# A change to a kernel

A Trainium2 kernel in raw Bass. Each change is traced through the code before it is run; then its result is given, and at the end why.

## The inputs

From the reference program:

~~~python
D_MODEL = 2048
BATCH = 1
SEQ = 256
DEPTH = 2
MIX_WIDTH = 2048
CONV_WIDTH = 1024
CONV_KERNEL = 31
MOBA_HEADS = 8
MOBA_HEAD_DIM = 128
MOBA_WIDTH = MOBA_HEADS * MOBA_HEAD_DIM
MOBA_BLOCK = 256
MOBA_TOPK = 3
MOBA_QCHUNK = 32
EVEN_IN = 3 * CONV_WIDTH + 4 * MOBA_WIDTH
DSA_HEADS = 16
DSA_HEAD_DIM = 128
DSA_WIDTH = DSA_HEADS * DSA_HEAD_DIM
Q_LORA = 512
KV_LORA = 256
IDX_HEADS = 16
IDX_DIM = 64
DSA_TOPK_MAX = 256
DSA_QCHUNK = 128
ODD_IN = Q_LORA + KV_LORA + IDX_DIM + IDX_HEADS + DSA_WIDTH
N_EVEN = (DEPTH + 1) // 2
N_ODD = DEPTH // 2
EPS = 1e-6
DEPTH_2 = 1
CHUNK = 64
GDN_HEAD_DIM = 128
GDN_WIDTH = D_MODEL // 2
GDN_HEADS = GDN_WIDTH // GDN_HEAD_DIM
SC_WIDTH = D_MODEL - GDN_WIDTH
GDN_CONV = 4
SC_CONV = 3
FFN_CONV = 3
N_MEM = 256
XATTN_HEADS = 4
XATTN_HEAD_DIM = D_MODEL // XATTN_HEADS
D_FF = ((8 * D_MODEL // 3 + 255) // 256) * 256
N_MIX_IN = 4 * GDN_WIDTH + 2 * GDN_HEADS + 3 * SC_WIDTH
_drawn_inputs = setup_inputs
def setup_inputs(seed=0):
    out = dict(first_inputs(seed))
    for name, value in second_inputs(seed + 1).items():
        if name != "x":
            out[name + "_2"] = value
    return out
def setup_inputs(seed=0):
    import zlib
    import numpy as np
    out = dict(_drawn_inputs(seed))
    spreads = {}
    factors = {'even_norm': 7.387,
     'even_b_glu': 8.0,
     'even_b_dw': 5.939,
     'even_conv_ln_g': 8.0,
     'even_conv_ln_b': 8.0,
     'even_b_pw': 6.928,
     'odd_norm': 4.069,
     'odd_q_norm': 5.566,
     'odd_kv_norm': 8.0,
     'odd_ik_ln_g': 5.506,
     'odd_ik_ln_b': 6.53,
     'mix_norm_2': 3.703,
     'gdn_out_norm_2': 34.821,
     'xattn_norm_2': 8.0,
     'mem_norm_2': 8.0,
     'ffn_norm_2': 21.149,
     'final_norm_2': 7.853}
    for name, (base, spread) in spreads.items():
        noise = np.random.default_rng([zlib.crc32(name.encode()), seed]).standard_normal(out[name].shape)
        drawn = base * np.exp(spread * noise) if base else spread * noise
        out[name] = jnp.asarray(drawn.astype(out[name].dtype))
    for name, factor in factors.items():
        out[name] = (out[name] * factor).astype(out[name].dtype)
    return out
~~~

## The kernel

This version passes the check below. Parts that the changes do not touch are left out, as marked.

~~~python
from contextlib import ExitStack, contextmanager
import numpy as np
import concourse.bass as bass
from concourse import mybir
F32 = mybir.dt.float32
F32R = mybir.dt.float32r
ACT = mybir.ActivationFunctionType
ALU = mybir.AluOpType
AX_X = mybir.AxisListType.X
P = 128
T = 256
TT = T // P
# ... lines 13 to 27 left out
GH = 8
# ... lines 29 to 36 left out
FFN_PARTS = [(0, 16), (16, 16), (32, 12)]
# ... lines 38 to 66 left out
    for p, (_, tiles) in enumerate(FFN_PARTS):
# ... lines 68 to 71 left out
        g.n0, g.s0, g.c0, g.d0, g.f0, g.w0 = n, st, c, paired, f, w
# ... lines 73 to 82 left out
class Chain:
    def __init__(self, eng, sem):
        self.eng, self.sem, self.n, self.reg = eng, sem, 0, None
    def count(self):
        return self.n if self.reg is None else self.n + self.reg
    def link(self, ins):
        self.n += 1
        ins.then_inc(self.sem, 1)
        self.eng.wait_ge(self.sem, self.count())
    @contextmanager
    def loop(self, first, end, step):
        n0 = self.n
# ... lines 95 to 100 left out
def param_rows(a):
# ... lines 102 to 116 left out
    for t, table in enumerate(tables):
        r = 0
        for name, src in table:
            cols[name] = t * P + r
            loads.append((t, r, name, src))
# ... lines 122 to 124 left out
    return loads, cols, len(tables)
class Steps:
    def __init__(self):
        self.count, self.place, self.order = {}, {}, []
# ... lines 129 to 135 stand in the diff
        def put(eng, *names):
# ... lines 137 to 144 stand in the diff
            ("cross", c), ("t_t", a), ("cross", d), ("t_t", b), ("v_turn", a, b), ("cross2", c), ("join", a),
# ... lines 146 to 160 stand in the diff
            ("join_c", b), ("join2_c", a, b), ("t_t_c", c), ("uw_c", a), ("t_t_c", d), ("uw_c", b), ("join_c", c),
            ("o_copy", a), ("join_c", d), ("o_copy", b), ("join2_c", c, d), ("o_square", (0,)), ("uw_c", c),
            ("o_root", (0,)), ("uw_c", d), ("o_copy", c, d), ("o_square", (1,)), ("o_root", (1,)))
    def add(self, eng, name, *key):
        self.count[eng] = self.count.get(eng, 0) + 1
        self.place[name, key] = (eng, self.count[eng])
        self.order.append((eng, name, key))
    def of(self, eng, first=0):
        return [(name, key) for e, name, key in self.order if e == eng][first:]
def build(nc, a, out):
    S = segments()
# ... lines 172 to 175 left out
    def place(name, shape, dt=F32, off=None):
        size = int(np.prod(shape[1:])) * (2 if dt == mybir.dt.bfloat16 else 4)
        if off is None:
            off, at[0] = at[0], (at[0] + size + 31) // 32 * 32
        assert base + off + size <= nc.sbuf_usable_end, (name, base + off + size - nc.sbuf_usable_end)
        return nc.alloc_sbuf_tensor_at(name, shape, dt, offset=base + off)
    KB = 1024
# ... lines 183 to 200 left out
    ident = place("ident", [P, P])
# ... lines 202 to 215 left out
    SCR = at[0]
    at[0] += 8 * KB + 256
    AR = at[0]
# ... lines 219 to 262 left out
    qkv = place("qkv", [P, 3 * GH, T], off=AR)
# ... lines 264 to 266 left out
    chp = place("chp", [P, PAD + T], off=SCR)
    mat = {}
    for i, (name, n) in enumerate((("triu", P), ("neg_u", P), ("strict_u", P), ("neg_bd", P), ("neg_c", CHUNK), ("eye_c", CHUNK))):
        mat[name] = place(name, [P, n], off=SCR + 2048 + i * 512)
    sm = {}
    for i, (name, k) in enumerate((("abt", TT * 16), ("beta", TT * GH), ("lg", TT * GH), ("at", TT * GH), ("sp", TT * GH),
                                   ("gcum", TT * GH), ("eg", TT * GH), ("dl", TT * GH), ("bg", TT * GH), ("alog", GH), ("dtb", GH))):
# ... lines 274 to 286 stand in the diff
                     "vb": halves["LL"], "kd": halves["PP"], "kbg": halves["PP"], "u": halves["RA"], "vn": halves["RA"],
                     "wT": halves["MM"], "P2s": halves["PP"], "P4s": halves["QQ"], "Ms": halves["QQ"]}
            if t:
                tiles["eg"] = tiles["qd"] = halves["eg"]
            for name, (pair_, k) in {"LT": ("LL", 0), "L": ("LL", 1), "P2": ("PP", 0), "P2T": ("PP", 1), "P4": ("QQ", 0),
                                     "P4T": ("QQ", 1), "M": ("QQ", 0), "MT": ("QQ", 1), "T0": ("QQ", 0), "XJ": ("QQ", 1),
                                     "R": ("RA", 0), "Aoff": ("RA", 1), "P8T": ("EE", 0), "DT": ("EE", 1), "WT": ("EE", 0),
# ... lines 294 to 299 stand in the diff
    o_std = place("o_std", [P, 2, GH], off=SCR + 7488)
    memin = place("memin", [P, TT, D], off=AR)
    xv = place("xv", [P, TT, D], off=AR)
    xv_hi = place("xv_hi", [P, TT, WIDE], F32R, off=STAGE)
    xv_lo = place("xv_lo", [P, TT, D], F32R, off=AR)
    xk = place("xk", [P, KT, T], off=AR + 16 * KB)
    xpt = place("xpt", [P, 2, TT, T], F32R, off=SCR + 4 * KB)
# ... lines 307 to 321 left out
    for _, tiles in FFN_PARTS:
# ... lines 323 to 331 left out
    ps = [nc.alloc_psum_tensor(f"ps{i}", [P, 512], F32) for i in range(8)]
    acc = ps[0:ACC]
    names = ["params_loaded", "tables_loaded", "tables_turned", "x_loaded00", "x_loaded01", "x_loaded10", "x_loaded11", "gain_loaded", "first_loaded", "second_loaded", "first_hi", "first_lo", "consts_ready", "rows_turned", "params_ready",
             "hi_ready", "lo_ready", "acc_ready", "drained", "summed", "gated", "posted",
             "row_ready", "emptied", "squared", "gained", "totalled", "std_ready", "rstd_ready", "scaled_dve", "scaled_act", "turned",
             "scaled_one", "based", "half_std", "half_rstd", "ht_hi", "ht_ready", "tiles_read", "agate_read", "hhi_ready", "h_ready", "x_normed", "gain1_loaded", "gain_out_loaded",
             "conv_tap", "bg_ready", "conv_total", "conv_mean", "conv_centred", "conv_sq", "conv_var", "conv_std", "conv_normed", "conv_silu",
             "scores_ready", "masked", "max_ready", "exp_done", "p_ready", "pt_turned", "pt_ready",
# ... lines 340 to 346 stand in the diff
    ukv_loaded = [nc.alloc_semaphore(f"ukv_loaded{i}") for i in range(UKV)]
    loaded = [nc.alloc_semaphore(f"ring_loaded{i}") for i in range(RING)]
    seg_of_chunk = {g.c0 + j: (g, j) for g in order for j in range(g.chunks)}
# ... lines 350 to 374 left out
    def emptied(g, units, add=0):
# ... lines 376 to 418 left out
    def ffn_src(g, i, b):
        t0, _ = FFN_PARTS[int(g.name[-1])]
        return wview(a["w_ffn_up_2"][0], g)[:, :, bass.ds(i * 2 * P + b * D_FF + t0 * P, 2 * P)]
    steps = Steps()
    def after(eng, name, *key):
        e, n = steps.place[name, key]
        eng.wait_ge(sem["gdn_" + e], n)
# ... lines 426 to 440 left out
    def _(sp):
# ... lines 442 to 487 left out
    def _(pool):
        ch = Chain(pool, sem["pool_chain"])
# ... lines 490 to 492 left out
        ch.link(pool.affine_select(out=ident[:], in_=ident[:], compare_op=ALU.not_equal, fill=1.0, base=0,
                                   pattern=[[-1, P]], channel_multiplier=1))
# ... lines 495 to 513 left out
        pool.wait_ge(sem["acc_ready"], S["o_gate1"].n0 + 8)
# ... lines 515 to 517 left out
        pool.dma_start(gain1[:], a["final_norm"].unsqueeze(0).to_broadcast([P, D])).then_inc(sem["gain1_loaded"], 16)
        pool.wait_ge(sem["ht_ready"], KT * 3)
        def select(m, cols, pattern, base_, mult, fill=0.0, op=ALU.is_ge):
# ... lines 521 to 528 left out
        for name, base_, fill in (("triu", 0, 0.0), ("neg_u", 0, NEG), ("strict_u", -1, 0.0)):
# ... lines 530 to 532 left out
        for b in range(P // CHUNK):
            r = slice(b * CHUNK, (b + 1) * CHUNK)
            ch.link(pool.tensor_copy(mat["neg_c"][r], mat["neg_bd"][r, r]))
            ch.link(pool.tensor_copy(mat["eye_c"][r], ident[r, r]))
# ... lines 537 to 542 stand in the diff
            up = S[f"f_up{p}"]
            if p:
                down = S[f"f_down{p - 1}"]
                pool.wait_ge(sem["acc_ready"], down.n0 + down.units)
# ... lines 547 to 557 left out
        pool.wait_ge(sem["acc_ready"], last.n0 + last.units)
        pool.dma_start(gain_out[:], a["final_norm_2"].unsqueeze(0).to_broadcast([P, D])).then_inc(sem["gain_out_loaded"], 16)
# ... lines 560 to 565 left out
    def bank_x(t, hh):
        return ps[(2 + 2 * hh, 6 - 6 * hh)[t]]
    def bank_y(t, hh):
        return ps[(3 + 2 * hh, 7 - 6 * hh)[t]]
# ... lines 570 to 585 left out
    for norm_, g_ in BEHIND.items():
# ... lines 587 to 604 left out
    def _(pe):
        mm = nc.tensor.matmul
        def highs_first(g, n):
# ... lines 608 to 616 left out
            ins.then_inc(sem["acc_ready"], 1)
        def unit(g, j, n, i=None, rhs=None, tiles_ready=None, norm=None, read=None):
# ... lines 619 to 652 left out
            ins.then_inc(sem["acc_ready"], 1)
# ... lines 654 to 671 left out
        def wide_unit(g, j, cat, tiles_ready, act0, parts=range(TT), tile=None, piece=None):
# ... lines 673 to 697 left out
            if t == TT - 1 and piece in (None, 3):
                ins.then_inc(sem["acc_ready"], 1)
# ... lines 700 to 780 left out
        nc.tensor.transpose(ps[1][:, 0:GAIN], rows[0:GAIN, 0, :], ident[0:GAIN, 0:GAIN]).then_inc(sem["rows_turned"], 1)
        for _ in range(12):
# ... lines 783 to 954 left out
        tr = nc.tensor.transpose
        rows_ = [slice(b * CHUNK, (b + 1) * CHUNK) for b in range(P // CHUNK)]
        first, second = rows_
        def four(o, lhs, rhs):
            for i in range(4):
                ins = mm(o[:, i * P:(i + 1) * P], lhs(i), rhs(i), start=True, stop=True)
            return ins
# ... lines 962 to 977 left out
        def ab_turn():
# ... lines 979 to 982 left out
        def cumsum():
            pe.wait_ge(sem["masks_ready"], 1)
            after(pe, "log_decay")
            lg = sm["lg"]
            for t in range(TT):
                r = lg[:, t * GH:(t + 1) * GH]
                mm(ps[3][:, t * GH:(t + 1) * GH], mat["triu"][:], r, start=True, stop=True)
                ins = mm(ps[3][:, 16 + t * GH:16 + (t + 1) * GH], ones[:], r, start=True, stop=True)
            return ins
# ... lines 992 to 1010 stand in the diff
            after(pe, "a_t", t, hh)
            return chunks4(bank_x(t, hh), lambda i, r: gt[2 * t + hh]["AT"][r, i, r], eye)
        def pow2(t, hh):
            after(pe, "attn" if t else "low", t, hh)
            chunks4(bank_y(t, hh), small(t, hh, "LT"), small(t, hh, "L"), 0)
            return chunks4(bank_y(t, hh), small(t, hh, "L"), small(t, hh, "LT"), 1)
        def pow4(t, hh):
            after(pe, "pow2_c", t, hh)
            after(pe, "aoff", t, hh)
# ... lines 1020 to 1022 left out
        def pow8(t, hh):
# ... lines 1024 to 1082 left out
        def o_state(t, hh):
# ... lines 1084 to 1087 left out
            for i in range(4):
                o = bank_y(t, hh)[:, i * P:(i + 1) * P]
                if t:
                    mm(o, gt[2 * t + hh]["qd"][:, i, :], state[:, 4 * hh + i, :], start=True, stop=False)
                ins = mm(o, gt[2 * t + hh]["attnT"][:, i, :], gt[2 * t + hh]["vn"][:, i, :], start=not t, stop=True)
            if t:
                return ins
            return four(bank_x(t, hh), tile(t, hh, "kd"), tile(t, hh, "vn"))
        def o_turn(t):
            after(pe, "o_scale", t)
# ... lines 1098 to 1104 stand in the diff
        def go(name, *key):
            code[name](*key).then_inc(sem["gdn_pe"], 1)
        def gdn_beside(s0):
            def also(j):
                s = s0 + j
                if s == 2:
# ... lines 1111 to 1126 stand in the diff
            go(name, *key)
        wide_seg("g_out", tiles_ready=H_GROUPS["gdn"], first=1, norm=4)
        pe.wait_ge(sem["ht_ready"], KT * norm_at[4] + 12)
        seg("x_k", norm=4)
# ... lines 1131 to 1202 left out
    def _(act):
        af = nc.scalar.activation
# ... lines 1205 to 1209 left out
        def split(g, j, n, i=None):
# ... lines 1211 to 1213 left out
            if i is not None or n >= WHL:
                act.wait_ge(sem["acc_ready"], kn - WHL + 1)
# ... lines 1216 to 1222 left out
        def drain(g, n, i=None):
# ... lines 1224 to 1226 left out
            act.wait_ge(sem["acc_ready"], kn + 1)
# ... lines 1228 to 1287 left out
        def drain_to(n1):
            for n in range(st["drained"], n1):
                drain(seg_of_unit[n][0], n)
            st["drained"] = max(st["drained"], n1)
        def late_silu(i):
            act.wait_ge(sem["posted"], S["g_qkv"].s0 + 4 * i + 4)
            v = qkv[:, bass.ds(4 * i, 4), :].rearrange("p a t -> p (a t)")
            af(v, v, ACT.Silu).then_inc(sem["qkv_silu"], 1)
        def seg(name, late=None, unrolled=False, tail=None):
            g = S[name]
            straight = g.units % 4 != 0 or g.name == "o_small" or unrolled or g.per_chunk > 2 or g.gated
            for j in range(g.units if straight else 4):
                split_to(g.n0 + j + 1)
                drain_to(g.n0 + j + 1 - LAG)
# ... lines 1302 to 1315 left out
        def section(name, ahead=WHL):
            drain_to(S[name].n0)
            split_to(min(S[name].n0 + ahead, UNITS))
        def group_done(g, c, t):
            if t == 0:
                act.wait_ge(sem["row_ready"], g.w0 + c + 1)
            else:
                act.wait_ge(sem["acc_ready"], g.n0 + 4 * c + 4)
# ... lines 1324 to 1328 left out
        def square(tile, which, t, c):
            if st["squared"] >= 2:
                act.wait_ge(sem["squared"], st["squared"] - 1)
            af(dump[:, st["squared"] % 2, :], tile, ACT.Square, scale=D ** -0.5, accum_out=part[:, which, t, c:c + 1]).then_inc(sem["squared"], 1)
# ... lines 1333 to 1341 left out
        def wide_seg(name, beside):
            g = S[name]
            for j in range(g.units):
                split_to(g.n0 + j + 1)
                drain_to(g.n0 + j + 1 - LAG)
# ... lines 1347 to 1350 left out
        def deviation(count, which=0):
            act.wait_ge(sem["totalled"], count)
            af(root[:, which, :], root[:, which, :], ACT.Sqrt, bias=eps[:]).then_inc(sem["std_ready"], 1)
# ... lines 1354 to 1362 left out
        def root_of(t, based, std, which=0):
            act.wait_ge(sem["squared"], st["squared"])
            act.wait_ge(sem["based"], based)
            af(root[:, 0, t:t + 1], part[:, which, t, 3:4], ACT.Sqrt, bias=so_far[:, which, t:t + 1]).then_inc(sem[std], 1)
        def halved_rows(k, roots, free, source):
            act.wait_ge(sem["rstd_ready"], roots)
            scaled(k, source, 1, 4)
            act.wait_ge(sem["acc_ready"], free.n0 + free.units)
            for p in range(8):
                hi(k, p)
        def halved_norm(k, roots, based, g, then):
            drain_to(S[then].n0)
# ... lines 1375 to 1386 left out
        def norm(k, source, roots, free):
# ... lines 1388 to 1390 left out
            for c in range(5):
                if c < 4:
                    scaled(k, row_of(source, c), c)
                if c >= 1:
# ... lines 1395 to 1398 left out
                    if c == 1 and free is not None:
                        act.wait_ge(sem["acc_ready"], free.n0 + free.units)
# ... lines 1401 to 1458 left out
        drain_to(agate.n0 + 6)
# ... lines 1460 to 1462 left out
        drain_to(agate.n0 + 7)
        functions_to("e_agate", 6)
        def conv_round(q):
            act.wait_ge(sem["agate_read"], q + 1)
            h_round(H_GROUPS["conv"] + q, 1, lambda _: conv[:, 4 * q:4 * q + 4],
                    lambda _: act.wait_ge(sem["conv_silu"], 4 * q + 4), 4 * q)
        def qe_round(q):
            if q == 0:
                act.wait_ge(sem["acc_ready"], agate.n0 + 8)
                act.wait_ge(sem["o_drained"], HEADS)
            h_round(H_GROUPS["qe"] + q, 1, lambda _: qe[:, 4 * q:4 * q + 4], lambda _: None, CT + 4 * q)
        def ya_round(q):
            if q == 0:
                act.wait_ge(sem["acc_ready"], pw.n0 + 8)
            h_round(H_GROUPS["ya"] + q, 1, lambda _: ya[:, 4 * q:4 * q + 4],
                    lambda _: act.wait_ge(sem["posted"], pw.s0 + 4 * q + 4), 4 * q)
# ... lines 1479 to 1485 left out
        for j in range(3):
            split_to(e_out.n0 + j + 1)
            drain_to(pw.n0 + 6 + j)
# ... lines 1489 to 1494 left out
        drain_to(S["o_gate0"].n0)
# ... lines 1496 to 1520 left out
        drain_to(S["o_gate1"].n0 - 2)
        split_to(S["o_gate1"].n0 + 1)
        drain_to(S["o_gate1"].n0)
        seg("o_gate1", index_beside)
        split_to(S["o_q"].n0 + 2)
        drain_to(S["o_q"].n0 - 2)
# ... lines 1527 to 1529 left out
        drain_to(S["o_q"].n0)
# ... lines 1531 to 1549 left out
        drain_to(S["o_out"].n0 - 2)
        ukt_copy(V_AHEAD)
        vk_copy(V_AHEAD - 1)
        drain_to(S["o_out"].n0)
# ... lines 1554 to 1583 left out
        drain_to(S["g_qkv"].n0)
# ... lines 1585 to 1605 left out
        flat4 = lambda t: t[:].rearrange("p a t -> p (a t)")
        def ab_exp():
            act.wait_ge(sem["gdn_loaded"], 32)
# ... lines 1609 to 1614 left out
        def cum_exp():
# ... lines 1616 to 1618 left out
        def to_last_exp():
            after(act, "to_last")
            return af(sm["dl"][:], sm["dl"][:], ACT.Exp)
        def l2_square(s):
            if s >= 1:
                after(act, "l2_scale", s - 1)
            else:
                act.wait_ge(sem["qkv_silu"], 6)
                after(act, "ab_turn")
            return af(l2[:], qkv[:, 2 * s:2 * s + 2, :], ACT.Square)
# ... lines 1629 to 1637 stand in the diff
        def copier(step, bank_, name):
            def go(t, hh):
                after(act, step, t, hh)
                return af(flat4(gt[2 * t + hh][name]), bank_(t, hh)[:], ACT.Copy)
            return go
        def small_copier(step, name):
            def go(t, hh):
                after(act, step, t, hh)
                return af(flat4(gt[2 * t + hh][name]), bank_x(t, hh)[:, 0:4 * CHUNK], ACT.Copy)
# ... lines 1647 to 1650 left out
        def t_t_c(t, hh):
            after(act, "t_t", t, hh)
            g_, o = gt[2 * t + hh], bank_x(t, hh)
# ... lines 1654 to 1675 left out
        def o_square(t):
# ... lines 1677 to 1679 left out
            for hh in range(2):
                ins = af(bank_x(t, hh)[:], flat(o_tok[:, 4 * hh:4 * hh + 4, :]), ACT.Square)
            return ins
        def o_root(t):
# ... lines 1684 to 1690 stand in the diff
        def go(name, *key):
            code[name](*key).then_inc(sem["gdn_act"], 1)
        def gdn_beside(s0):
            def also(i, b):
# ... lines 1695 to 1697 left out
                if s in (6, 10, 11):
                    go({6: "ab_exp", 10: "cum_exp", 11: "to_last_exp"}[s])
                if 12 <= s <= 27:
                    go("l2_root" if s % 2 else "l2_square", (s - 12) // 2)
                if s == 31:
                    for hh in range(2):
                        go("decay", 0, hh)
            return also
# ... lines 1706 to 1715 stand in the diff
            if (name, key) == ("d_turn_c", (1, 1)):
                ysc_round(1)
            if (name, key) == ("join2_c", (0, 1)):
                roots_table()
            if (name, key) == ("uw_c", (1, 1)):
# ... lines 1721 to 1724 left out
        for q in range(2):
            after(act, "o_gate", 1)
            af(h_hi[:, 4 * q:4 * q + 4], qkv[:, 4 * q:4 * q + 4], ACT.Copy).then_inc(sem["hhi_ready"], 1)
# ... lines 1728 to 1749 left out
        for j in range(x_v.units):
            split_to(x_v.n0 + j + 1)
            drain_to(x_v.n0 + j + 1 - LAG)
# ... lines 1753 to 1794 left out
        for j in range(16):
# ... lines 1796 to 1798 left out
            drain_to(S["x_q"].n0 + j + 1 - LAG)
            heads_beside(j)
        def o_round(q):
            if q < 3:
                act.wait_ge(sem["tiles_read"], 3 + q + 1)
            else:
                act.wait_ge(sem["acc_ready"], S["x_q"].n0 + 16)
            act.wait_ge(sem["o_drained"], A_X + q + 1)
            af(h_hi[:, 4 * q:4 * q + 4], xk[:, 4 * q:4 * q + 4], ACT.Copy).then_inc(sem["hhi_ready"], 1)
        for q in range(3):
            split_to(S["x_out"].n0 + q + 1)
            query_round(12 + q)
            drain_to(S["x_q"].n0 + 14 + q)
# ... lines 1812 to 1823 left out
        for p in range(3):
# ... lines 1825 to 1836 left out
            for j in range(down.units):
                split_to(down.n0 + j + 1)
                drain_to(down.n0 + j + 1 - LAG)
# ... lines 1840 to 1858 left out
    def _(dve):
        ch = Chain(dve, sem["dve_chain"])
        tt, stt = nc.vector.tensor_tensor, nc.vector.scalar_tensor_tensor
# ... lines 1862 to 1864 left out
        def split(g, j, n, i=None):
# ... lines 1866 to 1868 left out
            if g.wide:
                size = g.kq * WIDE
                u0 = ((n - g.n0) % 2) * size
                tt(flat(wlo[slot])[:, 0:size], flat(ring[c % RING])[:, u0:u0 + size],
                   flat(whi[slot])[:, 0:size].bitcast(F32), ALU.subtract).then_inc(sem["lo_ready"], 1)
                return
            u0 = ((n - g.n0) % g.per_chunk) * P
            tt(wlo[slot][:, 0:g.kt, 0:m], chunk(c % RING, g)[:, :, u0:u0 + m],
               whi[slot][:, 0:g.kt, 0:m].bitcast(F32), ALU.subtract).then_inc(sem["lo_ready"], 1)
# ... lines 1878 to 1963 left out
        def add(g, c):
            for t in range(TT):
                if t == 0:
                    dve.wait_ge(sem["row_ready"], g.w0 + c + 1)
                else:
                    dve.wait_ge(sem["acc_ready"], g.n0 + 4 * c + 4)
                v = x[:, t, c * WIDE:(c + 1) * WIDE]
                tt(v, v, pair(g, c)[t][:], ALU.add).then_inc(sem["emptied"], 1)
# ... lines 1972 to 1985 left out
        def total(squared, which=0):
            dve.wait_ge(sem["squared"], squared)
            return nc.vector.tensor_reduce(root[:, which, :], part[:, which], AX_X, ALU.add)
        def inverse(count, rstd, which=0):
            dve.wait_ge(sem["std_ready"], count)
            return nc.vector.reciprocal(rstd[:], root[:, which, :])
        def lo(k, p):
            b = turned_tiles(k, p)
            for kk in range(2):
                alone = k in HALVED and p == 0
                dve.wait_ge(sem["ht_hi"], KT * norm_at[k] + 2 * p + (kk + 1 if alone else 2))
                stt(h_lo[:, 2 * b + kk, :], turned(k, p, kk), col(NORMS[k], 2 * b + kk),
                    h_hi[:, 2 * b + kk, :].bitcast(F32), ALU.mult, ALU.subtract).then_inc(sem["ht_ready"], 1)
# ... lines 1999 to 2008 left out
        def add_row(g, t):
            if t == 0:
                dve.wait_ge(sem["row_ready"], g.w0 + 4)
            else:
                dve.wait_ge(sem["acc_ready"], g.n0 + 16)
            v = x[:, t, 3 * WIDE:]
            tt(v, v, pair(g, 3)[t][:], ALU.add).then_inc(sem["emptied"], 1)
        def base(squared, which=0):
# ... lines 2017 to 2028 left out
        def halved_norm(k, roots, halves, g, then):
# ... lines 2030 to 2032 left out
            inverse_of(0, "half_std", halves).then_inc(sem["half_rstd"], 1)
            dve.wait_ge(sem["half_rstd"], halves)
# ... lines 2035 to 2069 left out
        def h_rest(group0, q, source, tile0=0):
            dve.wait_ge(sem["hhi_ready"], group0 + q + 1)
            t = slice(tile0 + 4 * q, tile0 + 4 * q + 4)
            tt(h_lo[:, t], source, h_hi[:, t].bitcast(F32),
               ALU.subtract).then_inc(sem["h_ready"], 1)
# ... lines 2075 to 2089 left out
        def start_squares(t, cols, scratch, slot, count):
            v = x[:, t, cols]
            stt(scratch, v, 1.0, v, ALU.mult, ALU.mult, accum_out=part[:, 0, t, slot:slot + 1]).then_inc(sem["squared"], count)
# ... lines 2093 to 2155 left out
        def e_heads_beside(u0):
            taps = conv_taps(220, 7)
            def also(i, b):
# ... lines 2159 to 2175 left out
                if u_ == 13:
# ... lines 2177 to 2179 left out
                    tt(conv[:], conv[:], mean, ALU.subtract).then_inc(sem["conv_centred"], 1)
# ... lines 2181 to 2207 left out
        def key_beside(i, b):
# ... lines 2209 to 2231 left out
            if 4 * i + b == 6:
                dve.wait_ge(sem["hhi_ready"], H_GROUPS["cq"] + 1)
                tt(cq_lo[:], cq[:], cq_hi[:].bitcast(F32), ALU.subtract).then_inc(sem["h_ready"], 1)
# ... lines 2235 to 2276 left out
        tt(h_lo[:, 0:QT], cq[:], h_hi[:, 0:QT].bitcast(F32), ALU.subtract).then_inc(sem["h_ready"], 1)
# ... lines 2278 to 2287 left out
        def gate_rest(q):
# ... lines 2289 to 2291 left out
            tt(lo_, gate[:, 4 * q:4 * q + 4], hi_.bitcast(F32), ALU.subtract).then_inc(sem["h_ready"], 1)
# ... lines 2293 to 2316 left out
        def two_norms(t, squared, std, rstd, count):
# ... lines 2318 to 2320 left out
            stt(so_far[:, 1, t:t + 1], first, EPS, so_far[:, 1, t:t + 1], ALU.mult, ALU.add).then_inc(sem["based"], 1)
# ... lines 2322 to 2349 left out
        all4 = lambda m: m[:].unsqueeze(1).to_broadcast([P, 4, P])
        b4 = lambda bank_: bank_[:].rearrange("p (h c) -> p h c", h=4)
# ... lines 2352 to 2354 left out
        def ab_copy():
            after(dve, "ab_turn")
            dve.wait_ge(sem["gdn_loaded"], 32)
            ch.link(nc.vector.tensor_copy(sm["abt"][:], ps[2][:, 0:32]))
            return tt(t3("at"), t3("abt")[:, :, GH:2 * GH], sm["dtb"][:].unsqueeze(1).to_broadcast([P, TT, GH]), ALU.add)
        def log_decay():
            after(dve, "ab_exp")
            ch.link(stt(sm["lg"][:], sm["at"][:], 0.0, sm["sp"][:], ALU.max, ALU.add))
            return stt(t3("lg"), t3("lg"), -1.0, sm["alog"][:].unsqueeze(1).to_broadcast([P, TT, GH]), ALU.mult, ALU.mult)
        def to_last():
            after(dve, "cum_exp")
            return tt(sm["dl"][:], ps[3][:, 16:32], sm["gcum"][:], ALU.subtract)
# ... lines 2367 to 2372 stand in the diff
            ch.link(nc.vector.reciprocal(r, r))
# ... lines 2374 to 2395 stand in the diff
            after(dve, "gram", t, hh)
            g_ = gt[2 * t + hh]
            ch.link(tt(g_["AT"][:], b4(bank_x(t, hh)), g_["DB"][:], ALU.mult))
            for r in rows_:
                ins = tt(g_["LT"][r], g_["AT"][r, :, r], mat["neg_c"][r].unsqueeze(1).to_broadcast([CHUNK, 4, CHUNK]), ALU.mult)
            return ins
        def attn(t, hh):
            after(dve, "gram", t, hh)
            g_ = gt[2 * t + hh]
            return tt(g_["attnT"][:], b4(query_bank(t, hh)), g_["dT"][:], ALU.mult)
        def low(t, hh):
            after(dve, "a_turn", t, hh)
            return tt(gt[2 * t + hh]["L"][:], s4(bank_x(t, hh)), all4c(mat["neg_c"]), ALU.mult)
        def aoff(t, hh):
            after(dve, "low", t, hh)
            g_ = gt[2 * t + hh]
            tt(g_["Aoff"][:], s4(bank_x(t, hh)), g_["L"][:], ALU.add)
            return tt(g_["R"][:], g_["L"][:], all4c(mat["eye_c"]), ALU.add)
        def inv(step):
            def go(t, hh):
                after(dve, step, t, hh)
                g_ = gt[2 * t + hh]
                return tt(g_["R"][:], g_["R"][:], s4(bank_y(t, hh)), ALU.add)
            return go
        def one_minus(t, hh):
            after(dve, "cross_c", t, hh)
            g_ = gt[2 * t + hh]
# ... lines 2423 to 2432 left out
        def w_sum(t, hh):
            after(dve, "w_t", t, hh)
            g_ = gt[2 * t + hh]
            return tt(g_["WT"][:], s4(bank_y(t, hh)), g_["IMT"][:], ALU.add)
        def v_new(t, hh):
            after(dve, "w_state", t, hh)
            g_ = gt[2 * t + hh]
# ... lines 2440 to 2448 left out
        def o_scale(t):
            after(dve, "o_root", t)
            r = o_std[:, t, :]
            ch.link(nc.vector.reciprocal(r, r))
            return tt(o_tok[:], o_tok[:], r.unsqueeze(2).to_broadcast([P, GH, P]), ALU.mult)
        def o_gate(t):
            dve.wait_ge(sem["gated"], S["g_z"].g0 + 8)
            after(dve, "o_turn", t)
            for hh in range(2):
# ... lines 2458 to 2464 stand in the diff
        def go(name, *key):
            code[name](*key).then_inc(sem["gdn_dve"], 1)
        def gdn_beside(s0):
            def also(i, b):
# ... lines 2469 to 2474 stand in the diff
                    for hh in range(2):
                        go("log_diff", 0, hh)
            return also
        dve.wait_ge(sem["x_normed"], 1)
        for t in range(TT):
            ch.link(nc.vector.tensor_scalar(x[:, t, :], x[:, t, :], tok_rstd1[:, t:t + 1], None, ALU.mult))
# ... lines 2481 to 2487 left out
        seg("g_b", gdn_beside(24), unrolled=True)
        post_to(S["g_b"].n0 + 6)
        for hh in range(2):
            go("beta_decay", 0, hh)
        post_to(S["g_b"].n0 + 7)
        dve.wait_ge(sem["acc_ready"], S["g_b"].n0 + 6)
        for hh in range(2):
# ... lines 2495 to 2506 stand in the diff
            if (name, key) == ("k_scale", (1, 1)):
                ysc_rest(1)
            if (name, key) == ("v_new", (1, 1)):
                split_to(S["g_out"].n0 + 1)
            if (name, key) == ("o_gate", (0,)):
                split_to(S["g_out"].n0 + 2)
        split_to(S["g_out"].n0 + 3)
        for q in range(2):
            dve.wait_ge(sem["hhi_ready"], H_GROUPS["gdn"] + q + 3)
            k = slice(4 * q, 4 * q + 4)
            tt(h_lo[:, k], qkv[:, k], h_hi[:, k].bitcast(F32), ALU.subtract).then_inc(sem["h_ready"], 1)
# ... lines 2518 to 2561 left out
        def query_rest(j):
            dve.wait_ge(sem["xq_rounded"], j + 1)
            tt(xq_lo[:, j % XT, :], xq[:, j % XT, :], xq_hi[:, j % XT, :].bitcast(F32), ALU.subtract).then_inc(sem["xq_split"], 1)
        def value_rest(h):
            dve.wait_ge(sem["xv_rounded"], h + 1)
            cols = slice(h * WIDE, (h + 1) * WIDE)
            tt(xv_lo[:, :, cols], xv[:, :, cols], xv_hi[:].bitcast(F32), ALU.subtract).then_inc(sem["xv_split"], 1)
        def xpt_rest(h):
            dve.wait_ge(sem["xpt_rounded"], h + 1)
            tt(flat(xpt[:, 1]), ps[4 + h % 2][:], flat(xpt[:, 0]).bitcast(F32), ALU.subtract).then_inc(sem["pt_ready"], 1)
# ... lines 2572 to 2627 left out
        def last_scaled(t):
            v = x[:, t, 3 * WIDE:]
            stt(v, v, tok_rstd[:, t:t + 1], gain_out[:, 3 * WIDE:], ALU.mult, ALU.mult).then_inc(sem["out_scaled_dve"], 1)
# ... lines 2631 to 2667 left out
~~~

## The check

Each version is built for the chip and then run in the instruction-level simulator with its race detector on. The run must end, and the outputs must be finite and agree with the reference within bounds. A version can fail by a data race, a semaphore race, a deadlock, NaN or inf, wrong values, a read of memory that it has not written, or a refusal by the build. The simulator fills memory that was never written with NaN and refuses most reads of bytes that still belong to an earlier tile.

## Change 1, to the kernel above

~~~diff
--- before.py
+++ after.py
@@ -129,7 +129,7 @@
         add = self.add
         add("pe", "ab_turn"), add("dve", "ab_copy"), add("act", "ab_exp"), add("dve", "log_decay")
         add("pe", "cumsum"), add("act", "cum_exp"), add("dve", "to_last"), add("act", "to_last_exp")
-        add("dve", "factors")
+        add("pe", "rows_turn"), add("dve", "factors"), add("dve", "rows_copy")
         for s in range(8):
             add("act", "l2_square", s), add("pe", "l2_sum", s), add("act", "l2_root", s), add("dve", "l2_scale", s)
         a, b, c, d = (0, 0), (0, 1), (1, 0), (1, 1)
@@ -137,8 +137,7 @@
             for name, *keys in names:
                 for key in keys:
                     add(eng, name, *key)
-        put("pe", ("log_rows", a, b), ("gram", a, b), ("log_rows", c), ("a_turn", a, b), ("log_rows", d), ("pow2", a, b),
-            ("gram", c), ("pow4", a), ("gram", d), ("pow4", b), ("a_turn", c), ("pow8", a), ("a_turn", d), ("pow8", b),
+        put("pe", ("gram", a, b), ("a_turn", a, b), ("gram", c), ("pow2", a, b), ("gram", d), ("pow4", a, b), ("a_turn", c), ("pow8", a), ("a_turn", d), ("pow8", b),
             ("pow2", c), ("inv8m", a), ("pow2", d), ("inv8m", b), ("pow4", c), ("d_turn", a), ("pow4", d), ("d_turn", b),
             ("k_turn", a, b), ("pow8", c), ("cross", a), ("pow8", d), ("cross", b), ("inv8m", c), ("cross2", a),
             ("inv8m", d), ("cross2", b), ("d_turn", c), ("w_t", a), ("d_turn", d), ("w_t", b), ("k_turn", c, d),
@@ -146,15 +145,15 @@
             ("cross2", d), ("join", b), ("w_t", c), ("join2", a), ("w_t", d), ("join2", b), ("v_turn", c, d),
             ("t_t", c), ("uw", a), ("t_t", d), ("uw", b), ("join", c), ("o_state", a), ("join", d), ("o_state", b),
             ("join2", c, d), ("uw", c, d), ("w_state", c, d), ("o_turn", (0,)), ("o_state", c, d), ("o_turn", (1,)))
-        put("dve", ("log_diff", a, b), ("beta_decay", a, b), ("a_t", a, b), ("attn", a, b), ("low", a, b),
-            ("log_diff", c), ("aoff", a), ("beta_decay", c), ("log_diff", d), ("aoff", b), ("beta_decay", d), ("a_t", c),
+        put("dve", ("log_diff", a, b), ("beta_decay", a, b), ("a_t", a, b), ("attn", a, b), ("log_diff", c, d), ("low", a, b),
+            ("aoff", a, b), ("beta_decay", c, d), ("a_t", c),
             ("inv2", a), ("a_t", d), ("inv2", b), ("low", c), ("attn", c), ("inv4", a), ("low", d), ("attn", d),
             ("inv4", b), ("aoff", c, d), ("inv8", a, b), ("qd", c), ("inv2", c), ("qd", d), ("inv2", d), ("k_scale", a, b),
             ("inv4", c), ("one_minus", a), ("inv4", d), ("one_minus", b), ("inv8", c, d), ("w_sum", a, b),
             ("k_scale", c, d), ("one_minus", c, d), ("v_scale", a, b), ("w_sum", c, d), ("v_scale", c, d),
             ("state", a, b), ("o_total", (0,)), ("o_scale", (0,)), ("v_new", c, d), ("o_gate", (0,)), ("o_total", (1,)),
             ("o_scale", (1,)), ("o_gate", (1,)))
-        put("act", ("decay", a, b), ("decay_q", c), ("decay", c), ("decay_q", d), ("pow2_c", a, b), ("decay", d),
+        put("act", ("decay", a, b), ("decay", c, d), ("pow2_c", a, b),
             ("pow4_c", a, b), ("pow8_c", a, b), ("pow2_c", c, d), ("pow4_c", c), ("d_turn_c", a), ("pow4_c", d), ("d_turn_c", b),
             ("pow8_c", c), ("cross_c", a), ("pow8_c", d), ("cross_c", b), ("cross2_c", a, b), ("d_turn_c", c, d),
             ("cross_c", c), ("t_t_c", a), ("cross_c", d), ("t_t_c", b), ("cross2_c", c), ("join_c", a), ("cross2_c", d),
@@ -274,13 +273,15 @@
         sm[name] = place("g_" + name, [P, k], off=SCR + 5696 + i * 128)
     assert S["g_out"].n0 % WHL == 0
     W_OFF = RING * 16 * KB
-    gt = []
+    gt, rows_in = [], []
     for t in range(TT):
         for hh in range(2):
             off = W_OFF + hh * WHL * 8 * KB + t * 16 * KB
             halves = {}
-            for i, name in enumerate(("dT", "AT", "LL", "PP", "QQ", "RA", "EE", "MM")):
-                halves[name] = place(f"g{t}{hh}_{name}", [P, 4, P], off=off + i * 2 * KB)
+            rows_in.append(place(f"g{t}{hh}_rows", [P, 2, 4, P], off=off))
+            halves["dT"], halves["AT"] = rows_in[-1][:, 0], rows_in[-1][:, 1]
+            for i, name in enumerate(("LL", "PP", "QQ", "RA", "EE", "MM")):
+                halves[name] = place(f"g{t}{hh}_{name}", [P, 4, P], off=off + (i + 2) * 2 * KB)
             if t:
                 halves["eg"] = place(f"g{t}{hh}_eg", [P, 4, P], off=H_OFF + hh * 2 * KB)
             tiles = {"dT": halves["dT"], "attnT": halves["dT"], "DB": halves["AT"], "AT": halves["AT"], "TTr": halves["AT"],
@@ -294,6 +295,9 @@
                                      "M2": ("MM", 0), "IMT": ("MM", 1)}.items():
                 tiles[name] = flat(halves[pair_][:])[:, 4 * k * CHUNK:4 * (k + 1) * CHUNK].rearrange("p (h c) -> p h c", c=CHUNK)
             gt.append(tiles)
+    row_tiles = [place("gcum_rows", [P, P], off=SCR + 5120), place("beta_rows", [P, P], off=SCR + 7552),
+                 place("eg_rows", [P, P], off=SCR + 1056)]
+    spread = nc.dram_tensor("gdn_spread", (3, TT * GH * P), F32, kind="Internal").ap()
     state = place("state", [P, GH, P], off=H_OFF + 4 * KB)
     l2 = place("l2", [P, 2, T], off=XSQ)
     o_tok = place("o_tok", [P, GH, P], off=XSQ)
@@ -340,7 +344,7 @@
              "o_ready", "o_drained", "out_scaled_dve", "out_scaled_act", "stored",
              "cq_sq", "cq_stat", "cq_std", "cq_normed", "ik_sq", "ik_var", "ik_std", "ckv_normed", "iw_turned", "iw_ready", "ik_normed", "ik_copied",
              "idx_ready", "relu_ready", "idx_added", "top_ready", "uk_turned", "ukt_ready", "vk_ready", "vk_drained",
-             "qkv_silu", "masks_ready", "gdn_pe", "gdn_act", "gdn_dve", "gdn_loaded",
+             "qkv_silu", "masks_ready", "gdn_pe", "gdn_act", "gdn_dve", "gdn_loaded", "rows_stored", "rows_spread0", "rows_spread1", "rows_spread2",
              "mem_loaded", "mem_scaled", "xv_rounded", "xv_split", "xpt_rounded", "xk_rounded", "xk_split", "xq_rounded", "xq_split", "ffn_silu", "ffn_prod", "act_ready",
              "act_chain", "dve_chain", "pool_chain"]
     sem = {n: nc.alloc_semaphore(n) for n in names}
@@ -537,6 +541,18 @@
         pool.dma_start(sm["alog"][:], a["gdn_a_log_2"].to_broadcast([P, GH])).then_inc(sem["gdn_loaded"], 16)
         pool.dma_start(sm["dtb"][:], a["gdn_dt_bias_2"].to_broadcast([P, GH])).then_inc(sem["gdn_loaded"], 16)
         pool.memset(ones[0:1, 0:1], 1.0).then_inc(sem["masks_ready"], 1)
+        after(pool, "rows_copy")
+        for which in range(3):
+            pool.dma_start(spread[which].rearrange("(r c) -> r c", c=P), row_tiles[which][0:TT * GH, :]).then_inc(sem["rows_stored"], 16)
+        pool.wait_ge(sem["rows_stored"], 3 * 16)
+        for q in range(2 * TT):
+            pool.wait_ge(sem["acc_ready"], S["g_b"].n0 + 5 + 2 * (q // 2))
+            pool.dma_start(rows_in[q][:].rearrange("p w h c -> p w (h c)"), spread[0:2, q * 4 * P:(q + 1) * 4 * P].unsqueeze(0).to_broadcast([P, 2, 4 * P]))\
+                .then_inc(sem[f"rows_spread{q // 2}"], 16)
+        pool.wait_ge(sem["acc_ready"], S["g_b"].n0 + 8)
+        for q in (2, 3):
+            pool.dma_start(gt[q]["eg"][:].rearrange("p h c -> p (h c)"), spread[2:3, q * 4 * P:(q + 1) * 4 * P].to_broadcast([P, 4 * P]))\
+                .then_inc(sem["rows_spread2"], 16)
         pool.wait_ge(sem["h_ready"], H_GROUPS["gdn"] + 4)
         pool.dma_start(memin[:], a["mem_2"][0].rearrange("(t p) d -> p t d", p=P)).then_inc(sem["mem_loaded"], 16)
         for p, (_, tiles) in enumerate(FFN_PARTS):
@@ -992,19 +1008,19 @@
         def l2_sum(s):
             after(pe, "l2_square", s)
             return mm(ps[4][:], ones[:], l2[:].rearrange("p a t -> p (a t)"), start=True, stop=True)
-        def log_rows(t, hh):
+        def rows_turn():
+            after(pe, "cum_exp")
+            for which, name in enumerate(("gcum", "beta", "eg")):
+                ins = tr(ps[2][0:TT * GH, which * P:(which + 1) * P], sm[name][:], ident[:])
+            return ins
+        def qk(which, t, hh):
+            return lambda i: qkv[:, which * GH + 4 * hh + i, t * P:(t + 1) * P]
+        def gram(t, hh):
             after(pe, "l2_scale", 7)
             if t:
                 after(pe, "attn", 0, 1)
                 if hh:
                     pe.wait_ge(sem["posted"], S["g_b"].s0 + 8)
-            one = lambda name: lambda i: sm[name][:, t * GH + 4 * hh + i:t * GH + 4 * hh + i + 1].to_broadcast([P, P])
-            four(bank_x(t, hh), one("lg"), lambda i: mat["triu"][:])
-            return four(bank_y(t, hh), one("beta"), lambda i: ident[:])
-        def qk(which, t, hh):
-            return lambda i: qkv[:, which * GH + 4 * hh + i, t * P:(t + 1) * P]
-        def gram(t, hh):
-            after(pe, "beta_decay" if t else "log_diff", t, hh)
             four(bank_x(t, hh), qk(1, t, hh), qk(1, t, hh))
             return four(query_bank(t, hh), qk(1, t, hh), qk(0, t, hh))
         def a_turn(t, hh):
@@ -1098,7 +1114,7 @@
             for hh in range(2):
                 ins = turn4(bank_y(t, hh), lambda i: o_tok[:, 4 * hh + i, :])
             return ins
-        code = dict(ab_turn=ab_turn, cumsum=cumsum, l2_sum=l2_sum, log_rows=log_rows, gram=gram, a_turn=a_turn,
+        code = dict(ab_turn=ab_turn, cumsum=cumsum, rows_turn=rows_turn, l2_sum=l2_sum, gram=gram, a_turn=a_turn,
                     pow2=pow2, pow4=pow4, pow8=pow8, inv8m=inv8m, d_turn=d_turn, k_turn=k_turn, cross=cross, cross2=cross2,
                     w_t=w_t, t_t=t_t, v_turn=v_turn, join=join, join2=join2, uw=uw, w_state=w_state, o_state=o_state,
                     o_turn=o_turn)
@@ -1111,16 +1127,18 @@
                     go("ab_turn")
                 if s == 6:
                     go("cumsum")
+                if s == 8:
+                    go("rows_turn")
                 if 10 <= s <= 24 and s % 2 == 0:
                     go("l2_sum", (s - 10) // 2)
-                if s in (28, 30):
+                if s == 29:
                     for hh in range(2):
-                        go({28: "log_rows", 30: "gram"}[s], 0, hh)
+                        go("gram", 0, hh)
             return also
         seg("g_ab")
         for i, name in enumerate(("g_z", "g_c", "g_h", "g_b")):
             seg(name, also=gdn_beside(8 * i))
-        for name, key in steps.of("pe", 14):
+        for name, key in steps.of("pe", 13):
             if (name, key) == ("o_turn", (1,)):
                 after(pe, "o_gate", 0)
                 wide_unit(S["g_out"], 0, h_cat, H_GROUPS["gdn"], None)
@@ -1629,9 +1647,6 @@
         def l2_root(s):
             after(act, "l2_sum", s)
             return af(l2[:].rearrange("p a t -> p (a t)"), ps[4][:], ACT.Sqrt, bias=eps[:])
-        def decay_q(t, hh):
-            after(act, "log_rows", t, hh)
-            return af(flat4(gt[2 * t + hh]["eg"]), bank_x(t, hh)[:], ACT.Exp)
         def decay(t, hh):
             after(act, "log_diff", t, hh)
             return af(gt[2 * t + hh]["dT"][:], gt[2 * t + hh]["dT"][:], ACT.Exp)
@@ -1684,7 +1699,7 @@
             after(act, "o_total", t)
             return af(o_std[:, t, :], o_std[:, t, :], ACT.Sqrt, bias=eps[:], scale=1.0 / P)
         code = dict(ab_exp=ab_exp, cum_exp=cum_exp, to_last_exp=to_last_exp, l2_square=l2_square, l2_root=l2_root,
-                    decay_q=decay_q, decay=decay, pow2_c=copier("pow2", bank_y, "P2s"), pow4_c=copier("pow4", bank_x, "P4s"),
+                    decay=decay, pow2_c=copier("pow2", bank_y, "P2s"), pow4_c=copier("pow4", bank_x, "P4s"),
                     pow8_c=small_copier("pow8", "P8T"), d_turn_c=small_copier("d_turn", "DT"),
                     cross_c=copier("cross", bank_x, "Ms"), cross2_c=small_copier("cross2", "M2"), t_t_c=t_t_c, join_c=join_c,
                     join2_c=join2_c, uw_c=uw_c, o_copy=o_copy, o_square=o_square, o_root=o_root)
@@ -1706,10 +1721,13 @@
         seg("g_ab")
         for i, name in enumerate(("g_z", "g_c", "g_h", "g_b")):
             seg(name, gdn_beside(8 * i), tail="g_z" if name == "g_c" else None)
+        drain_to(S["g_b"].n0 + 7)
+        for hh in range(2):
+            go("decay", 1, hh)
         drain_to(S["g_b"].n0 + 8)
         def ysc_round(q):
             af(h_hi[:, CT + 4 * q:CT + 4 * q + 4], ysc[:, 4 * q:4 * q + 4], ACT.Copy).then_inc(sem["hhi_ready"], 1)
-        for name, key in steps.of("act", 21):
+        for name, key in steps.of("act", 23):
             go(name, *key)
             if (name, key) == ("d_turn_c", (0, 1)):
                 ysc_round(0)
@@ -2367,6 +2385,11 @@
         def factors():
             after(dve, "to_last_exp")
             return tt(sm["bg"][:], sm["beta"][:], sm["eg"][:], ALU.mult)
+        def rows_copy():
+            after(dve, "rows_turn")
+            for which in range(3):
+                ins = nc.vector.tensor_copy(row_tiles[which][0:TT * GH, :], ps[2][0:TT * GH, which * P:(which + 1) * P])
+            return ins
         def l2_scale(s):
             after(dve, "l2_root", s)
             r = l2[:]
@@ -2374,22 +2397,19 @@
             v = qkv[:, 2 * s:2 * s + 2, :]
             return stt(v, v, (P ** -0.5) if s < 4 else 1.0, r, ALU.mult, ALU.mult)
         def log_diff(t, hh):
-            if t:
-                after(dve, "decay_q", t, hh)
-            else:
-                after(dve, "log_rows", t, hh)
+            dve.wait_ge(sem[f"rows_spread{t}"], 2 * 16)
             dve.wait_ge(sem["masks_ready"], 1)
+            g_ = gt[2 * t + hh]
             for i in range(4):
                 c = t * GH + 4 * hh + i
-                ins = stt(gt[2 * t + hh]["dT"][:, i, :], bank_x(t, hh)[:, i * P:(i + 1) * P], sm["gcum"][:, c:c + 1], mat["neg_u"][:],
-                          ALU.subtract, ALU.add)
-            return ins
+                stt(g_["dT"][:, i, :], g_["dT"][:, i, :], sm["gcum"][:, c:c + 1], mat["neg_u"][:], ALU.subtract, ALU.add)
+            return tt(g_["DB"][:], g_["DB"][:], all4(mat["strict_u"]), ALU.mult)
         def beta_decay(t, hh):
             after(dve, "decay", t, hh)
             g_ = gt[2 * t + hh]
-            ch.link(tt(g_["DB"][:], g_["dT"][:], all4(mat["strict_u"]), ALU.mult))
-            return tt(g_["DB"][:], g_["DB"][:], b4(bank_y(t, hh)), ALU.mult)
+            return tt(g_["DB"][:], g_["dT"][:], g_["DB"][:], ALU.mult)
         def qd(t, hh):
+            dve.wait_ge(sem["rows_spread2"], 2 * 16)
             g_ = gt[2 * t + hh]
             return tt(g_["qd"][:], qkv[:, 4 * hh:4 * hh + 4, t * P:(t + 1) * P], g_["eg"][:], ALU.mult)
         def a_t(t, hh):
@@ -2458,7 +2478,7 @@
                 v, cols = slice(4 * hh, 4 * hh + 4), slice(t * P, (t + 1) * P)
                 ins = stt(qkv[:, v, cols], b4(bank_y(t, hh)), col("gdn_out"), gz[:, v, cols], ALU.mult, ALU.mult)
             return ins
-        code = dict(ab_copy=ab_copy, log_decay=log_decay, to_last=to_last, factors=factors, l2_scale=l2_scale,
+        code = dict(ab_copy=ab_copy, log_decay=log_decay, to_last=to_last, factors=factors, rows_copy=rows_copy, l2_scale=l2_scale,
                     log_diff=log_diff, beta_decay=beta_decay, a_t=a_t, attn=attn, qd=qd, aoff=aoff, low=low, inv2=inv("pow4"), inv4=inv("pow8"),
                     inv8=inv("inv8m"), one_minus=one_minus, k_scale=k_scale, v_scale=v_scale, w_sum=w_sum, v_new=v_new,
                     state=state_step, o_total=o_total, o_scale=o_scale, o_gate=o_gate)
@@ -2469,6 +2489,8 @@
                 s = s0 + 4 * i + b
                 if s in (6, 7, 10, 12):
                     go({6: "ab_copy", 7: "log_decay", 10: "to_last", 12: "factors"}[s])
+                if s == 12:
+                    go("rows_copy")
                 if 13 <= s <= 27 and s % 2:
                     go("l2_scale", (s - 13) // 2)
                 if s == 31:
@@ -2495,12 +2517,14 @@
             go("a_t", 0, hh)
         for hh in range(2):
             go("attn", 0, hh)
+        for hh in range(2):
+            go("log_diff", 1, hh)
         def ysc_rest(q):
             dve.wait_ge(sem["hhi_ready"], H_GROUPS["gdn"] + q + 1)
             k = slice(CT + 4 * q, CT + 4 * q + 4)
             tt(h_lo[:, k], ysc[:, 4 * q:4 * q + 4], h_hi[:, k].bitcast(F32), ALU.subtract).then_inc(sem["h_ready"], 1)
         post_to(S["g_b"].n0 + 8)
-        for name, key in steps.of("dve", 20):
+        for name, key in steps.of("dve", 23):
             go(name, *key)
             if (name, key) == ("k_scale", (0, 1)):
                 ysc_rest(0)
~~~

### Trace

1. The hunks in order.
- Step lists: `rows_turn` and `rows_copy` added; `log_rows` and `decay_q` removed; `log_diff`/`decay` for t=1 moved earlier.
- Layout: `dT` and `AT` become halves of one [P,2,4,P] tile, `rows_in`. New `row_tiles` at SCR+5120, +7552 and +1056, and DRAM `spread`.
- Four new semaphores.
- Pool: three stores, four broadcast loads into `rows_in`, two into `eg`.
- PE: `rows_turn` into ps[2]; `gram` takes over the `log_rows` waits and loses `after(pe, "beta_decay" if t else "log_diff", t, hh)`.
- PE hooks: s==8 and s==29, slice 13.
- ACT: `decay_q` gone, `decay(1,*)` before the last drain, slice 23.
- DVE: `rows_copy`; `log_diff` in place plus the mask on `DB`; `beta_decay` is one multiply without `ch.link`; `qd` waits on `rows_spread2`; slice 23.

2. Do the slices match what is issued by hand? PE: 3 + 8 `l2_sum` + 2 `gram` = 13. ACT: 3 + 16 + 2 + 2 = 23. DVE: 5 + 8 + 2 + 2 + 2 + 2 + 2 = 23, with the next entry `low` a. Hand issue follows list order, so every `after` count names the intended step.

3. Space for `row_tiles`, 512 bytes each. The masks end at SCR+2048+6*512 = 5120, and `gcum_rows` takes 5120..5632, below `sm` at 5696. The eleven `sm` tiles end at 7104. `o_std` at 7488 holds 64 bytes and ends at 7552; `beta_rows` takes 7552..8064 of 8448. `eg_rows` takes 1056..1568. `PAD` and some SCR users are left out; no printed overlap appears.

4. `rows_turn` transposes [P,16] into ps[2][0:16, 128*which...], 384 columns in one bank. Its inputs `gcum` and `eg` are covered by `after(pe, "cum_exp")`, since `to_last` reads `gcum` after the same step. The writer of `beta` is in left-out lines. ps[2] was last read by `ab_copy`, which is before `log_decay`, `cumsum` and `cum_exp`. The next writer is `gram(0,0)`, after `l2_scale` 7, which follows `rows_copy` in DVE order. There is no bank overlap.

5. Can PE at s=8 wait for ever on ACT's `cum_exp` at s=10? The existing pair `l2_sum(0)` at s=10 and `l2_square(0)` at s=12 has the same distance, with the same drains in between. ACT at 10 needs only `cumsum` from PE at 6. DVE at 12 needs `to_last_exp` at 11 and `rows_turn` at 8. Nothing cycles on the printed lines.

6. DRAM path: Pool waits for `rows_copy`, stores three [16,128] tiles, and waits for 48 before reading. The Trainium skill (DMA: Bandwidth & Descriptors) makes the full completion count the point at which data has landed, and 3*16 is the full count. The broadcast loads read `q*512 .. (q+1)*512`. With q = 2t+hh that is column t*8+4*hh, matching the `sm` columns. For q=0 heads 0..3 of t=0 arrive, for q=3 heads 4..7 of t=1. Each `rows_spread` semaphore gets 32 and is waited at 32.

7. Destinations: `rows_in` starts at t*16 KB within each `WHL*8 KB` half, in 8 KB slots. `WHL` itself is not printed; the layout fits 4, with g_b.n0 divisible by it. Then slot 0 is unit 4's, freed at `acc_ready` n0+5, and slot 2 is unit 6's, freed at n0+7. The waits are 5 + 2*(q//2) = 5, 5, 7, 7. `eg` lies in the H area and waits for n0+8, all of g_b. These close.

8. Values. Formerly bank_x held sum_k lg[k]*triu[k,n], which is gcum[n], and bank_y held beta[n]. Now `dT[:, i]` holds gcum[n] and `DB` holds beta[n]. `log_diff` subtracts the per-partition gcum and adds `neg_u`. `DB` becomes beta*strict, then times decay. `eg` is exp(gcum). The arithmetic agrees.

9. Does DVE at `log_diff(1,*)` hang? It needs `acc_ready` n0+7. ACT has drained five units by the end of g_b's segment, so PE units 5 and 6 can go. ACT then waits for `log_diff(1,*)`, which does not need drain 8. `post_to(n0+8)` follows `log_diff` on DVE. No cycle.

10. Same-engine dependencies on DVE, since a link and a wait were removed. `log_diff` writes `DB`, `beta_decay` reads it. Between them stands `after(dve, "decay", t, hh)`, and ACT's `decay` waited for `log_diff`, whose last instruction carries the increment. Closed.

11. `beta_decay` writes `DB`; `a_t` reads it in `ch.link(tt(g_["AT"][:], b4(bank_x(t, hh)), g_["DB"][:], ALU.mult))`. What orders this?
- Old t=0: the `ch.link` inside `beta_decay(0,1)` proved `beta_decay(0,0)` complete, and the link in `a_t(0,0)` covered `(0,1)`.
- Old t=1: `gram(1,hh)` waited for `beta_decay(1,hh)`, and `a_t` waits for `gram`.
- New t=0: `post_to(S["g_b"].n0 + 7)` stands between; its body is left out and may contain a link.
- New t=1: DVE issues `aoff` a, b, then `beta_decay` (1,0), `beta_decay` (1,1), `a_t` (1,0), with no hook between.

12. The waits of that last stretch. `beta_decay(1,1)` waits for `decay(1,1)`, which depends on `log_diff(1,1)`, earlier than `beta_decay(1,0)`. `a_t(1,0)` waits for `gram(1,0)`, which waits for `l2_scale` 7 and `attn(0,1)`, both earlier still. So no wait observes `beta_decay(1,0)`'s increment before its `DB` is read. For `a_t(1,1)` the first `ch.link` of `a_t(1,0)` comes after `beta_decay(1,1)` and covers it.

13. Is queue order enough? The Trainium skill (VectorE: DVE Perf Modes) says the drain does not make a same-engine read-after-write safe; it lists a semaphore, or one intervening Vector operation, as removing the measured staleness. `beta_decay(1,1)` does intervene, so stale values are unlikely. A detector that counts only semaphores still sees an unordered write and read. The kernel's style points that way: `aoff` has `after(dve, "low", t, hh)` on its own engine even though other instructions stood between.

14. Remaining: `attn(1,*)` reads `dT` written by ACT, covered by the `decay` wait in `beta_decay`. `gram(1,1)` keeps its wait on `posted`. The body of `query_bank` is left out. `qd` waits for both `eg` loads. `rows_in[-1][:, 0]` yields [P,4,P], so later indexing holds.

15. Weighing. Layout, values, DMA counts and progress close. The one open place is the unobserved write of `DB` by `beta_decay(1,0)` before `a_t(1,0)`, present on every schedule. Whether it is reported depends on the detector's treatment of one engine's own pipeline, and the explicit links everywhere suggest it is. The forecast is a data race on `DB` of tile (1,0), with a pass as the alternative should one intervening instruction suffice.

Verdict before the run: it fails with a data race (chance of passing: 40 in 100).

### Result

The version failed with a data race.

~~~text
RaceCondition: Single-core race (core 0)
READ(g10_rows_142) without proper synchronization with prior op WRITE(g10_rows_142) which is DVE instruction #1200, but this READ is only synchronized with DVE instructions through #1195.
Prior Instruction I-17985 : DVE TensorTensor wait:S[gdn_act]>=22 out=[dt.float32@g10_rows_142_set+512:[[1024, 128], [1, 512]]] in=[dt.float32@g10_rows_142_set:[[1024, 128], [1, 512]], dt.float32@g10_rows_142_set+512:[[1024, 128], [1, 512]]] op=AluOpType.mult  update:S[gdn_dve]++1
Current Instruction I-17989 : DVE TensorTensor wait:S[gdn_pe]>=16 out=[dt.float32@g10_rows_142_set+512:[[1024, 128], [1, 512]]] in=[dt.float32@ps6_set:[[512, 128], [1, 512]], dt.float32@g10_rows_142_set+512:[[1024, 128], [1, 512]]] op=AluOpType.mult  update:S[dve_chain]++1
~~~

## Trying a fix

Steps 11 and 12 found it: DVE #1200, waiting for gdn_act>=22, is `beta_decay(1,0)` writing `DB` in g10_rows; I-17989, waiting for gdn_pe>=16, is `a_t(1,0)`, synchronized only through #1195. `a_t` needs its own `beta_decay` wait, which also serves t=0.

~~~diff
--- before.py
+++ after.py
@@ -2414,4 +2414,5 @@
             return tt(g_["qd"][:], qkv[:, 4 * hh:4 * hh + 4, t * P:(t + 1) * P], g_["eg"][:], ALU.mult)
         def a_t(t, hh):
+            after(dve, "beta_decay", t, hh)
             after(dve, "gram", t, hh)
             g_ = gt[2 * t + hh]
~~~

The wait names the step that wrote the same `DB`, issued earlier on the same engine, so it closes the pair for all four tiles and cannot deadlock. The uncounted increment of `beta_decay(1,1)` follows in DVE order, as with `low` before `aoff`. The remaining risk is a later fault hidden by this one, such as a bank in the left-out `query_bank` or an overlap of `row_tiles`; a pass is more likely. Chance of passing: 82 in 100.

The patched version passed the check.

The run confirms that the added wait clears the reported race and that the check finds no second fault; the patched version was not run on a chip. The patch cures the fault and keeps the whole change. It gives up only the freedom of `a_t` to start before its own `beta_decay` has completed. Whether the t=0 tiles needed the wait was not tested alone.

## Why change 1 failed

The deciding rule is the message's: DVE queue order alone does not synchronise a read after a write. The VectorE skill page agrees that same-engine order does not make it safe.

Before the change the t=1 pair was closed through PE: `after(pe, "beta_decay" if t else "log_diff", t, hh)` stood in `gram`, and `a_t` waits for `gram`. Harm on a chip is unclear: that page says one intervening DVE operation removed the measured staleness, and `beta_decay(1,1)` intervenes; not run on a chip.

The trace in hindsight. The right cause was reached, and steps 11 and 12 decided it. One remark is false: step 3's "no printed overlap appears". The printed `xpt` covers SCR+4096 to SCR+8192, so it shares addresses with `gcum_rows` and `beta_rows`, as it already did with masks and `sm` tiles; the patched version keeps this layout and passes, so it is not the fault. Step 13's doubt, whether one intervening instruction satisfies the detector, is settled: it does not. Step 11 left t=0 open on the unprinted `post_to`; the report concerns t=1, and the patched version adds the wait for both, so what protected t=0 likely lies in those left-out lines. Step 7 took `WHL` as 4, and step 9's five drained units rested on left-out lines; the patched version's pass supports their conclusions in the simulator only. No second fault showed.

To carry over. When a wait on another engine or a chain link is deleted because its stated purpose is gone, list every same-engine read that it also covered, and check that a wait or an explicit drain still orders each after its producer, the wait being on the producer's increment, on that of a later compute instruction of the same engine, or through another engine; DVE queue order alone does not count for the detector.
